# A change to a kernel

A Trainium2 kernel in raw Bass for eight cores. Each change is traced through the code before it is run; then its result is given, and at the end why.

## The inputs

From the reference program:

~~~python
D_MODEL = 2048
BATCH = 4
SEQ = 2048
DEPTH = 1
DEC_BATCH = 128
DEC_SEQ = 8
PAST_LEN = 16384
POOL_WINDOWS = (2, 4, 8, 16)
POOL_MAX = 16
D_POOL = D_MODEL // 2
POOL_GROUP = D_POOL // 4
POOL_OUT_GROUP = D_MODEL // 4
N_HEADS = 8
DK = 128
DV = 256
D_QK = N_HEADS * DK
D_V = N_HEADS * DV
RET_CHUNK = 128
ROPE_BASE = 10000.0
D_FF = 5632
CONV_K = 3
EPS = 1e-6
IN_SPLITS = (D_POOL, D_QK, D_QK, D_V, D_V, D_MODEL, D_MODEL)
N_IN = sum(IN_SPLITS)
def setup_inputs(seed: int = 0) -> dict:
    key = jax.random.key(seed)
    ks = jax.random.split(key, 20)
    f32 = jnp.float32
    nrm = lambda k, s: jax.random.normal(k, s, f32)
    return {
        "x_prompt": nrm(ks[0], (BATCH, SEQ, D_MODEL)),
        "x_sample": nrm(ks[1], (DEC_BATCH, DEC_SEQ, D_MODEL)),
        "state_pool": nrm(ks[2], (DEC_BATCH, POOL_MAX - 1, D_POOL)),
        "state_ret": 0.1 * nrm(ks[3], (DEC_BATCH, N_HEADS, DK, DV)),
        "state_conv": nrm(ks[4], (DEC_BATCH, CONV_K - 1, 2 * D_FF)),
        "g_pre_mix": 1.0 + 0.02 * nrm(ks[5], (D_MODEL,)),
        "w_in": nrm(ks[6], (D_MODEL, N_IN)) * D_MODEL ** -0.5,
        "w_pool": nrm(ks[7], (4, POOL_GROUP, POOL_OUT_GROUP)) * POOL_GROUP ** -0.5,
        "pool_scale": 1.0 + 0.1 * nrm(ks[8], (D_MODEL,)),
        "gn_gain": 1.0 + 0.02 * nrm(ks[9], (D_V,)),
        "w_out": nrm(ks[10], (D_MODEL, D_MODEL)) * D_MODEL ** -0.5,
        "g_post_mix": 1.0 + 0.02 * nrm(ks[11], (D_MODEL,)),
        "g_pre_ffn": 1.0 + 0.02 * nrm(ks[12], (D_MODEL,)),
        "w_up": nrm(ks[13], (D_MODEL, 2 * D_FF)) * D_MODEL ** -0.5,
        "conv_w": nrm(ks[14], (CONV_K, 2 * D_FF)) * CONV_K ** -0.5,
        "conv_b": 0.01 * nrm(ks[15], (2 * D_FF,)),
        "w_down": nrm(ks[16], (D_FF, D_MODEL)) * D_FF ** -0.5,
        "g_post_ffn": 1.0 + 0.02 * nrm(ks[17], (D_MODEL,)),
    }
~~~

## The kernel

This version passes the check below. Parts that the changes do not touch are left out, as marked.

~~~python
from contextlib import ExitStack
import numpy as np
import concourse.bass as bass
import concourse.mybir as mybir
from concourse.bass_utils import run_bass_kernel_spmd
F32 = mybir.dt.float32
BF16 = mybir.dt.bfloat16
AF = mybir.ActivationFunctionType
ALU = mybir.AluOpType
D = 2048
NIN = 11264
DFF = 5632
H = 8
DK = 128
DV = 256
EPS = 1e-6
NJ = 44
NCORES = 8
GAMMA = [1.0 - 2.0 ** (-5.0 - h) for h in range(H)]
GC_P = [g ** 128 for g in GAMMA]
GC_S = [g ** 8 for g in GAMMA]
CTX, SMP = 0, 9
LOOP = [9, 0, 1, 2, 3, 4, 5, 6, 7, 8]
NF = 1154
SUB = [(0, 386), (386, 770), (770, 1154)]
ROW = 1186
NCV = 1184
class Sem:
    def __init__(self, handle):
        self.h = handle
        self.value = {}
        self.count = 0
    def up(self, key=None, n=1):
        self.count += n
        if key is not None:
            self.value[key] = self.count
        return n
    def at(self, key, numbering):
        return self.value.get(key, 0) if numbering else self.value[key]
class Nothing:
    def __getattr__(self, name):
        return lambda *a, **k: self
class Program:
    def __init__(self, engine, numbering):
        self.engine = engine
        self.numbering = numbering
        self.met = {}
    def wait_ge(self, sem, key):
        self.reach(sem, sem.at(key, self.numbering))
    def wait_own(self, sem):
        self.reach(sem, sem.count)
    def reach(self, sem, v):
        if v > self.met.get(sem, 0):
            self.met[sem] = v
            self.engine.wait_ge(sem.h, v)
def bc(ap, pos, n):
    dims = [list(d) for d in ap.ap]
    dims.insert(1 + pos, [0, n])
    return bass.AP(ap.tensor, ap.offset, dims)
def cols_of(ti):
    return (0, 2) if ti == CTX else (2 + 128 * (ti - 1), 2 + 128 * ti)
def hp_steps():
    steps = []
    cast, seq = [0], [0]
    def sample(k):
        for _ in range(k):
            if cast[0] < 16:
                steps.append(("cast", cast[0]))
                cast[0] += 1
            if seq[0] < 16 and cast[0] > min(seq[0] + 2, 15):
                steps.append(("seq", seq[0]))
                seq[0] += 1
                if seq[0] == 16:
                    steps.append(("so", 0))
    for n in range(10):
        steps.append(("qk", n))
        if n >= 1:
            steps.append(("tr", n - 1))
        if n >= 2:
            sample(1)
# ... lines 81 to 112 left out
HP_STEPS = hp_steps()
TA_AFTER = {1: 0, 2: 1, 4: 2, 5: 3, 7: 4, 8: 5, 10: 6, 11: 7, 13: 8, 14: 9}
UNITS = [(0, 0), (0, 1), (1, 0), (1, 1), (2, 0), "h2", (2, 1), (0, 2), (1, 2), (2, 2)]
UNITS += [(u, c) for u in range(3, 2 * NJ) for c in range(3)]
UP_BANKS = [0, 1, 2, 3, 6, 7, 4, 5]
DOWN_GROUPS = [[[0, 1, 2, 3, 4], [5, 6, 7, 8]], [[0, 1, 2], [3, 4, 5], [6, 7, 8]], [[0, 1, 2], [3, 4, 5], [6, 7, 8]],
               [[0, 1, 2], [3], [4], [5], [6], [7], [8]]]
def ot_bank(n):
    return 4 if n == 0 else 3 if n >= 8 else 2
def down_slot(i):
    return (i + 10) % 16
def build_program():
    nc = bass.Bass("TRN2", target_bir_lowering=False)
    def din(name, shape):
        return nc.dram_tensor(name, list(shape), F32, kind="ExternalInput").ap()
    def dout(name, shape):
        return nc.dram_tensor(name, list(shape), F32, kind="ExternalOutput").ap()
# ... lines 130 to 133 left out
    sr = din("sr", [16, H, DK, DV])
# ... lines 135 to 151 left out
    x1d = nc.dram_tensor("x1d", [9, 128, D], F32).ap()
    fgd = nc.dram_tensor("fgd", [9, 128, 1536], F32).ap()
# ... lines 154 to 159 left out
    nr_s = dout("nr_s", [16, H, DK, DV])
    es = ExitStack()
    with es:
        A = {}
        def place(base, limit, *parts):
            o = base
            for name, nbytes in parts:
                A[name] = o
                o += (nbytes + 31) // 32 * 32
            assert o <= limit, (parts[0][0], o, limit)
            return o
        B_HT, B_MT, B_MISC, B_W, B_F, TOTAL = 0, 40960, 77888, 143936, 209472, 212800
# ... lines 172 to 177 left out
        place(A["G"], B_F, ("x0", 8192), ("x1", 8192), ("x2", 8192))
        place(B_MISC, B_W, ("t1", 2048), ("t2", 2048), ("cs", 5120), ("htok", 28672), ("kp", 14336), ("cs0", 3584),
              ("xa0", 4096), ("xa1", 4096))
        place(A["htok"], B_W, ("mask0", 2048), ("mask1", 2048), ("u", 5120), ("zT", 4640), ("Rf", 2048), ("Rbf", 1024),
              ("qk0", 1024), ("qk1", 1024), ("qkT0", 1024), ("qkT1", 1024), ("v0", 1024), ("v1", 1024), ("vS", 1024),
              ("STm0", 512), ("STm1", 512), ("kpp0", 512), ("kpp1", 512), ("kS", 512), ("on0", 1024), ("on1", 1024),
              ("uo", 1024), ("bands", 2560), ("wpool", 2048), ("qTm", 8192), ("st", 8192), ("Rb", 4096),
              ("kppm", 1024), ("spare", 544))
        place(A["st"], B_W, ("sret", 4 * NF), ("sr", 4 * NF), ("sa", 4 * NF))
        place(B_MISC, B_W, ("bx0", 8192), ("bx1", 8192), ("yg", 8192), ("bb0", 4096), ("bb1", 4096), ("GB", 8192))
        place(B_W - 16384, B_W, ("UT", 16384))
        place(B_MT, B_W, ("actT", NJ * 2304))
        place(B_W, B_F, ("UP", 24576), ("ur0", 4 * ROW), ("ur1", 4 * ROW), ("ur2", 4 * ROW), ("cv0", 4 * NCV),
# ... lines 191 to 196 left out
        arena = es.enter_context(nc.sbuf_tensor("arena", [128, TOTAL // 4], F32))
        ps = es.enter_context(nc.psum_tensor("ps", [128, 4096], F32))
        def V(name, nbytes, dt=F32, pat=None, boff=0, **kw):
            o = A[name] + boff
            ap = arena[:, o // 4:(o + nbytes) // 4]
            if dt == BF16:
                ap = ap.bitcast(BF16)
            if pat:
                ap = ap.rearrange(pat, **kw)
            return ap
        def PSf(b0, nb=1):
            return ps[:, b0 * 512:(b0 + nb) * 512]
        def PSb(b0, nb=1):
            return ps[:, b0 * 512:(b0 + nb) * 512].bitcast(BF16)
        def PH(half):
            return ps[:, half * 256:(half + 1) * 256]
        def S(name):
            return Sem(es.enter_context(nc.semaphore(name)))
        p_tr, p_k, p_M, p_qk, p_v, p_u, p_R, p_att, p_g, p_out, p_h2, p_up, p_dn = map(S, (
            "p_tr", "p_k", "p_M", "p_qk", "p_v", "p_u", "p_R", "p_att", "p_g", "p_out", "p_h2", "p_up", "p_dn"))
        v_nrm, v_hT, v_rot0, v_M, v_rot, v_st, v_gn, v_uo, v_m, v_b, v_h2, v_cv, v_dn = map(S, (
            "v_nrm", "v_hT", "v_rot0", "v_M", "v_rot", "v_st", "v_gn", "v_uo", "v_m", "v_b", "v_h2", "v_cv", "v_dn"))
        a_nrm, a_M, a_v, a_u, a_kpp, a_T, a_st, a_gn, a_z, a_cast, a_sg, a_b, a_cv, a_gl, a_dn = map(S, (
            "a_nrm", "a_M", "a_v", "a_u", "a_kpp", "a_T", "a_st", "a_gn", "a_z", "a_cast", "a_sg", "a_b", "a_cv",
            "a_gl", "a_dn"))
# ... lines 222 to 224 left out
        d_x = [S("d_x%d" % i) for i in range(3)]
        d_wk = [[S("d_wk%d_%d" % (b, h)) for h in range(2)] for b in range(2)]
        d_qk = [S("d_qk%d" % i) for i in range(2)]
        d_v = [S("d_v%d" % i) for i in range(2)]
        d_g = [S("d_g%d" % i) for i in range(6)]
        d_mask = [S("d_mask%d" % i) for i in range(2)]
        d_st = [S("d_st%d" % i) for i in range(4)]
        d_sto = [S("d_sto%d" % i) for i in range(4)]
        d_wo = [S("d_wo%d" % i) for i in range(16)]
        d_bx = [S("d_bx%d" % i) for i in range(2)]
        d_x1 = [S("d_x1%d" % i) for i in range(2)]
        d_ut = [S("d_ut%d" % i) for i in range(2)]
        d_up = [S("d_up%d" % i) for i in range(3)]
        d_dn = [S("d_dn%d" % i) for i in range(16)]
# ... lines 239 to 257 left out
        rowmask = tab[:, 64:80]
# ... lines 259 to 265 left out
        WK = [V(("QK", "Vw")[b], 16384, BF16, "p (k n) -> p k n", k=16) for b in range(2)]
        QK = V("QK", 16384, BF16, "p (k n) -> p k n", k=16)
        Vw = V("Vw", 16384, BF16, "p (k n) -> p k n", k=16)
        Uw = V("Uw", 8192, BF16, "p (k n) -> p k n", k=16)
        G = [V("G", 4096, BF16, "p (k n) -> p k n", boff=4096 * i, k=16) for i in range(6)]
        WO = V("WO", 65536, BF16, "p (k n) -> p k n", k=16)
# ... lines 272 to 285 left out
        qkT = [V("qkT%d" % i, 1024, BF16, "p (h n) -> p h n", h=4) for i in range(2)]
# ... lines 287 to 290 left out
        kS = V("kS", 512, BF16, "p (h n) -> p h n", h=2)
        on = [V("on%d" % i, 1024, BF16) for i in range(2)]
        onS = V("kppm", 1024, BF16)
        uo = V("uo", 1024)
        bands = V("bands", 1024, BF16, "p (b n) -> p b n", b=4)
        bandh = V("bands", 512, BF16, "p (a n) -> p a n", boff=1024, a=2)
        spb = V("bands", 1024, BF16, "p (a n) -> p a n", boff=1536, a=2)
        wpool = V("wpool", 2048, BF16, "p (k n) -> p k n", k=2)
        qTm = V("qTm", 8192, BF16, "p (h n) -> p h n", h=2)
        Rs = [V("st", 2048, F32, "p (h v) -> p h v", boff=2048 * i, h=2) for i in range(4)]
        Rb = [V("Rb", 1024, BF16, "p (h v) -> p h v", boff=1024 * i, h=2) for i in range(4)]
        kppm = [V("kppm", 512, BF16, "p (h n) -> p h n", boff=512 * i, h=2) for i in range(2)]
        sret, sgr, sga = (V(nm, 4 * NF) for nm in ("sret", "sr", "sa"))
        bx = [V("bx%d" % i, 8192) for i in range(2)]
        yg = V("yg", 8192)
        bb = [V("bb%d" % i, 4096, BF16) for i in range(2)]
        GB = V("GB", 8192)
        UT = [V("UT", 8192, BF16, "p (k n) -> p k n", boff=8192 * i, k=16) for i in range(2)]
        UP = [V("UP", 8192, BF16, "p (k n) -> p k n", boff=8192 * i, k=16) for i in range(3)]
# ... lines 310 to 313 left out
        DS = [V("hT", 4096, BF16, "p (k n) -> p k n", boff=4096 * i, k=4) for i in range(10)]
        DS += [V("UP", 4096, BF16, "p (k n) -> p k n", boff=4096 * i, k=4) for i in range(6)]
        GD = V("GD", 8192)
# ... lines 317 to 319 left out
        dx = [V("dx%d" % i, 8192) for i in range(2)]
        def flat(ap):
            return ap.rearrange("p k n -> p (k n)")
        def xsrc(ti):
            if ti == SMP:
                return xs
            return xall[(7 + ti) * 128:(8 + ti) * 128, :]
        def is_smp(n):
            return 1 if n == 0 else 0
        def gate_no(fc, wh, c):
            return 12 * fc + 3 * wh + c
        def tensor_program(e, w):
            freed = {}
            def claim(*halves):
                for hf in halves:
                    for dep in freed.get(hf, ()):
                        w.wait_ge(*dep)
            def release(halves, *deps):
                for hf in halves:
                    freed[hf] = deps
            def transpose_x(idx):
                pb = 4 + 2 * (idx % 2)
                src = htok[idx] if idx < 7 else xa[idx % 2]
                w.wait_ge(a_nrm, ("h", idx))
                claim(*range(2 * pb, 2 * pb + 4))
                pv = PSb(pb, 2)
                for kc in range(16):
                    ins = e.transpose(out=pv[:, kc * 128:(kc + 1) * 128], in_=src[:, kc * 128:(kc + 1) * 128],
                                      identity=identb)
                ins.then_inc(p_tr.h, p_tr.up(idx))
                release(range(2 * pb, 2 * pb + 4), (v_hT, idx))
            def k_proj(blk, t):
                bank = (7 * blk + t) % 4
                w.wait_ge(v_hT, t)
                claim(2 * bank, 2 * bank + 1)
                for kc in range(16):
                    w.wait_ge(d_wk[blk][kc // 8], "all")
                    ins = e.matmul(PSf(bank), lhsT=hT0[:, kc, t * 128:(t + 1) * 128], rhs=WK[blk][:, kc, :],
                                   start=(kc == 0), stop=(kc == 15))
                ins.then_inc(p_k.h, p_k.up((blk, t)))
                release((2 * bank, 2 * bank + 1), (v_rot0, (blk, t)))
# ... lines 361 to 383 left out
            for hp in range(4):
                for step, n in HP_STEPS:
# ... lines 386 to 440 left out
                    elif step == "o":
                        w.wait_ge(v_st, ("S", hp, n))
                        w.wait_ge(a_v, (hp, n))
                        w.wait_ge(a_st, rbf_key)
                        claim(10, 11)
                        for h in range(2):
                            e.matmul(PH(10 + h), lhsT=STm[n % 2][:, h, :], rhs=vb[n % 2][:, h * 256:(h + 1) * 256],
                                     start=True, stop=False)
                            ins = e.matmul(PH(10 + h), lhsT=qkT[n % 2][:, h, :], rhs=Rbf[:, h, :], start=False,
                                           stop=True)
                        ins.then_inc(p_att.h, p_att.up(("o", hp, n)))
                        release((10, 11), (a_gn, (hp, n)))
                        w.wait_ge(a_kpp, (hp, n))
                        claim(12, 13)
                        for h in range(2):
                            ins = e.matmul(PH(12 + h), lhsT=kpp[n % 2][:, h, :], rhs=vb[n % 2][:, h * 256:(h + 1) * 256],
                                           start=True, stop=True)
                        ins.then_inc(p_att.h, p_att.up(("kv", hp, n)))
                        release((12, 13), (v_st, ("R", hp, n)))
                        rbf_key = ("R", hp, n)
                    elif step == "z":
# ... lines 462 to 465 left out
                        for cc in range(2):
# ... lines 467 to 476 left out
                            else:
                                e.matmul(pz[:, cc, :], lhsT=u[ti][:, ch], rhs=bands[:, 0 if ti == 1 else 1, :],
                                         start=True, stop=False)
                                ins = e.matmul(pz[:, cc, :], lhsT=u[ti - 1][:, ch], rhs=bands[:, 2, :], start=False,
                                               stop=True)
                        ins.then_inc(p_att.h, p_att.up(("z", hp, n)))
                        release((6, 7), (a_z, (hp, n)))
                    elif step == "ot":
# ... lines 485 to 489 left out
                        for c in range(4):
                            ins = e.transpose(out=pv[:, c * 128:(c + 1) * 128], in_=src[:, c * 128:(c + 1) * 128],
                                              identity=identb)
                        ins.then_inc(p_att.h, p_att.up(("ot", hp, n)))
                        release((2 * ob, 2 * ob + 1), (a_T, ("ot", hp, n)))
                    elif step == "sv":
                        w.wait_ge(v_st, ("S", hp, 0))
                        w.wait_ge(a_v, (hp, 0))
                        claim(14, 15)
                        for h in range(2):
                            ins = e.matmul(PH(14 + h), lhsT=STm[0][:, h, :], rhs=vS[:, h * 256:(h + 1) * 256],
                                           start=(h == 0), stop=False, skip_group_check=True)
                        ins.then_inc(p_att.h, p_att.up(("sv", hp)))
                    elif step == "seq":
                        s = n
                        w.wait_ge(v_st, ("qTm", hp))
                        w.wait_ge(a_cast, (hp, s))
                        for h in range(2):
                            ins = e.matmul(PH(14 + h), lhsT=qTm[:, h, s * 128:(s + 1) * 128], rhs=Rb[s % 4][:, h, :],
                                           start=False, stop=(s == 15), skip_group_check=True)
                        ins.then_inc(p_att.h, p_att.up(("qR", hp, s)))
                        w.wait_ge(v_st, ("km", hp, s))
                        claim(8, 9)
                        for h in range(2):
                            ins = e.matmul(PH(8 + h), lhsT=kppm[s % 2][:, h, :], rhs=vS[:, h * 256:(h + 1) * 256],
                                           start=True, stop=True)
                        ins.then_inc(p_att.h, p_att.up(("skv", hp, s)))
                        release((8, 9), (v_st, ("Rs", hp, s)))
                    elif step == "so":
# ... lines 519 to 547 left out
            def transpose_h2(t):
                pb = 4 * (t % 2)
                nr = 2 if t == CTX else 128
                w.wait_ge(a_b, ("xb", t))
                claim(*range(2 * pb, 2 * pb + 4))
                pv = PSb(pb, 2)
                for kc in range(16):
                    ins = e.transpose(out=pv[:, kc * 128:kc * 128 + nr], in_=bb[t % 2][0:nr, kc * 128:(kc + 1) * 128],
                                      identity=identb[0:nr, 0:nr])
                ins.then_inc(p_h2.h, p_h2.up(t))
                release(range(2 * pb, 2 * pb + 4), (v_h2, t))
# ... lines 559 to 615 left out
        RD = D ** -0.5
        def scalar_program(e, w):
# ... lines 618 to 642 left out
            def deviation(hp, n):
                b = gns[n % 2]
                w.wait_ge(v_gn, ("var", hp, n))
                e.activation(out=b[:, 16:18], in_=b[:, 16:18], func=AF.Sqrt, scale=1.0, bias=0.0).then_inc(
                    a_gn.h, a_gn.up(("sd", hp, n)))
            def normalise(hp, n, half):
                w.wait_ge(v_gn, ("rs", hp, n))
                dst = onS if n == 0 else on[n % 2]
                b = gns[n % 2]
                for h in range(2):
                    e.activation(out=dst[:, h * 256:(h + 1) * 256], in_=PH(half + h), func=AF.Identity,
                                 scale=b[:, 16 + h:17 + h], bias=b[:, 18 + h:19 + h]).then_inc(
                        a_gn.h, a_gn.up((hp, n)))
            for hp in range(4):
                for step, n in HP_STEPS:
                    ti = LOOP[n] if isinstance(n, int) and n < 10 else None
                    if step == "vb":
                        w.wait_ge(p_v, (hp, n))
                        e.copy(out=vS if n == 0 else vb[n % 2], in_=PSf(1)).then_inc(a_v.h, a_v.up((hp, n)))
                    elif step == "u":
                        w.wait_ge(p_u, (hp, n))
                        e.copy(out=u[ti], in_=PH(4)).then_inc(a_u.h, a_u.up((hp, n)))
                    elif step == "R":
                        w.wait_ge(v_st, ("R0", hp))
                        e.copy(out=Rbf, in_=Rf).then_inc(a_st.h, a_st.up(("R0", hp)))
                    elif step == "tr":
                        w.wait_ge(v_rot, (hp, n))
                        dst = kS if n == 0 else kpp[n % 2]
                        for h in range(2):
                            e.activation(out=dst[:, h, :], in_=qk[n % 2][:, 2 + h, :], func=AF.Copy,
                                         scale=zeta[:, is_smp(n), 2 * hp + h:2 * hp + h + 1]).then_inc(
                                a_kpp.h, a_kpp.up((hp, n)))
                        w.wait_ge(p_att, ("tr", hp, n))
                        e.copy(out=qkT[n % 2], in_=PH(6).bitcast(BF16).rearrange("p (h n) -> p h n", h=4)).then_inc(
                            a_T.h, a_T.up(("tr", hp, n)))
                    elif step == "o":
                        deviation(hp, n)
                        if n < 9:
                            w.wait_ge(v_st, ("R", hp, n))
                            e.copy(out=Rbf, in_=Rf).then_inc(a_st.h, a_st.up(("R", hp, n)))
                        normalise(hp, n, 10)
                    elif step == "so":
                        deviation(hp, 0)
                        normalise(hp, 0, 14)
                    elif step == "z":
                        w.wait_ge(p_att, ("z", hp, n))
                        c0, c1 = cols_of(ti)
                        e.copy(out=zT[:, :, c0:c1], in_=PH(6).rearrange("p (c n) -> p c n", c=2)[:, :, 0:c1 - c0]
                               ).then_inc(a_z.h, a_z.up((hp, n)))
                    elif step == "ot":
                        w.wait_ge(p_att, ("ot", hp, n))
                        c0, c1 = cols_of(ti)
                        pv = PH(2 * ot_bank(n)).bitcast(BF16).rearrange("p (c n) -> p c n", c=4)
                        e.copy(out=mT[:, 4 * hp:4 * hp + 4, c0:c1], in_=pv[:, :, 128 - (c1 - c0):128]).then_inc(
                            a_T.h, a_T.up(("ot", hp, n)))
                    elif step == "cast":
                        w.wait_ge(d_st[n % 4], (hp, n))
                        if n >= 4:
                            w.wait_ge(p_att, ("qR", hp, n - 4))
                        e.copy(out=Rb[n % 4], in_=Rs[n % 4]).then_inc(a_cast.h, a_cast.up((hp, n)))
                    elif step == "g":
                        fc, wh, c = n
                        c0, c1 = SUB[c]
                        bank = (0, 1, 2, 7)[gate_no(fc, wh, c) % 4]
                        if fc == 0 and wh == 0 and c == 0:
                            for b in range(4):
                                w.wait_ge(d_sto[b], (hp, 12 + b))
                            w.wait_ge(v_st, ("Rs", hp, 15))
                            w.wait_own(a_gn)
                            w.wait_own(a_cast)
                        if c == 0 and fc > 0:
                            w.wait_ge(v_m, ("m", hp, fc - 1))
                        w.wait_ge(p_g, (hp, fc, wh, c))
# ... lines 716 to 746 left out
            def gelu(j):
                w.wait_ge(v_cv, ("c", 2 * j + 1))
                e.activation(out=cv[(2 * j + 1) % 3], in_=cv[(2 * j + 1) % 3], func=AF.Gelu_apprx_tanh).then_inc(
                    a_gl.h, a_gl.up(j))
            k = 0
            for item in UNITS:
# ... lines 753 to 769 left out
                if c == 0:
                    e.copy(out=uu[:, 0:386], in_=pb[:, 0:386]).then_inc(a_cv.h, a_cv.up())
                    e.activation(out=cc[:, 0:384], in_=pb[:, 2:386], func=AF.Identity, scale=w2, bias=bb_).then_inc(
                        a_cv.h, a_cv.up((un, c)))
# ... lines 774 to 808 left out
        def vector_program(e, w):
            def root(idx):
                rs = stat[:, 2 * idx + 1:2 * idx + 2]
                w.wait_ge(a_nrm, ("sd", idx))
                e.reciprocal(out=rs, in_=rs).then_inc(v_nrm.h, v_nrm.up(idx))
            def evict_x(idx):
                pb = 4 + 2 * (idx % 2)
                c0 = (idx if idx < 7 else LOOP[idx - 7]) * 128
                w.wait_ge(p_tr, idx)
                e.tensor_tensor(out=(hT0 if idx < 7 else hT)[:, :, c0:c0 + 128],
                                in0=PSb(pb, 2).rearrange("p (k n) -> p k n", k=16), in1=bc(gT[:, 0, :], 1, 128),
                                op=ALU.mult).then_inc(v_hT.h, v_hT.up(idx))
            def turn(src, cs, sem):
                w.wait_own(sem)
                e.tensor_tensor(out=V("t1", 2048, F32, "p (g d) -> p g d", g=8),
                                in0=src.rearrange("p (g d) -> p g d", g=8), in1=bc(cs[:, 0:64], 0, 8),
                                op=ALU.mult).then_inc(sem.h, sem.up())
                sv = src.rearrange("p (h d) -> p h d", h=4)
                sinb = bc(cs[:, 64:128], 0, 4)
                e.scalar_tensor_tensor(out=t2[:, :, 0:64], in0=sv[:, :, 64:128], scalar=-1.0, in1=sinb, op0=ALU.mult,
                                       op1=ALU.mult).then_inc(sem.h, sem.up())
                e.tensor_tensor(out=t2[:, :, 64:128], in0=sv[:, :, 0:64], in1=sinb, op=ALU.mult).then_inc(
                    sem.h, sem.up())
                w.wait_own(sem)
            def rotary0(blk, t):
                w.wait_ge(p_k, (blk, t))
                turn(PSf((7 * blk + t) % 4), cs0[:, t, :], v_rot0)
                e.tensor_tensor(out=t1, in0=t1, in1=t2, op=ALU.add).then_inc(v_rot0.h, v_rot0.up())
                w.wait_own(v_rot0)
                e.tensor_tensor(out=kp[t][:, blk * 512:(blk + 1) * 512].rearrange("p (h d) -> p h d", h=4), in0=t1,
                                in1=bc(dtab[:, t, 4 * blk:4 * blk + 4], 1, 128), op=ALU.mult).then_inc(
                    v_rot0.h, v_rot0.up((blk, t)))
# ... lines 841 to 854 left out
            for fc in range(16):
# ... lines 856 to 858 left out
                e.tensor_scalar(out=Mall[:, 2:4, fc * 256:(fc + 1) * 256],
                                in0=PSf(2 * (fc % 2) + 1).rearrange("p (q n) -> p q n", q=2),
                                scalar1=gT[:, 0, fc:fc + 1], scalar2=None, op0=ALU.mult).then_inc(
                    v_M.h, v_M.up(fc))
                if fc in TA_AFTER:
                    evict_x(7 + TA_AFTER[fc])
            def stats(hp, n, key, half):
                b = gns[n % 2]
                w.wait_ge(p_att, key)
                if gn_last[n % 2] is not None:
                    w.wait_ge(a_gn, gn_last[n % 2])
                gn_last[n % 2] = (hp, n)
                w.wait_own(v_gn)
                for h in range(2):
                    e.bn_stats(out=b[:, 6 * h:6 * h + 6], in_=PH(half + h)).then_inc(v_gn.h, v_gn.up())
                w.wait_own(v_gn)
                for h in range(2):
                    e.bn_aggr(out=b[:, 12 + 2 * h:14 + 2 * h], in_=b[:, 6 * h:6 * h + 6]).then_inc(v_gn.h, v_gn.up())
                w.wait_own(v_gn)
                mv = b[:, 12:16].rearrange("p (h c) -> p h c", c=2)
                e.tensor_tensor(out=b[:, 16:18], in0=mv[:, :, 1], in1=epsd[:, is_smp(n), 2 * hp:2 * hp + 2],
                                op=ALU.add).then_inc(v_gn.h, v_gn.up(("var", hp, n)))
            def scales(hp, n):
                b = gns[n % 2]
                mv = b[:, 12:16].rearrange("p (h c) -> p h c", c=2)
                w.wait_ge(a_gn, ("sd", hp, n))
                e.reciprocal(out=b[:, 16:18], in_=b[:, 16:18]).then_inc(v_gn.h, v_gn.up())
                w.wait_own(v_gn)
                e.scalar_tensor_tensor(out=b[:, 18:20], in0=mv[:, :, 0], scalar=-1.0, in1=b[:, 16:18], op0=ALU.mult,
                                       op1=ALU.mult).then_inc(v_gn.h, v_gn.up(("rs", hp, n)))
# ... lines 889 to 892 left out
            w.wait_ge(p_tr, 16)
            e.memset(qTm, 0.0).then_inc(v_st.h, v_st.up("zero"))
            w.wait_ge(d_cs, "all")
            for hp in range(4):
                for step, n in HP_STEPS:
# ... lines 898 to 905 left out
                    elif step == "u" and n in (0, 9):
                        w.wait_ge(a_u, (hp, n))
                        if (hp, n) != (0, 0):
                            w.wait_ge(d_np, (hp, 0) if n == 9 else (hp - 1, 9))
                        e.tensor_copy(out=uo, in_=PH(4)).then_inc(v_uo.h, v_uo.up((hp, n)))
                    elif step == "R":
                        w.wait_ge(p_R, hp)
                        if hp > 0:
                            w.wait_ge(d_nr, hp - 1)
                        w.wait_own(v_st)
                        e.tensor_copy(out=Rf, in_=PSf(6).rearrange("p (h v) -> p h v", h=2)).then_inc(
                            v_st.h, v_st.up(("R0", hp)))
                    elif step == "tr" and n == 0:
                        w.wait_ge(a_T, ("tr", hp, 0))
                        w.wait_ge(v_st, "zero")
                        for h in range(2):
                            base = qTm[:, h, :]
                            diag = bass.AP(base.tensor, base.offset, [list(base.ap[0]), [136, 16], [1, 8]])
                            e.tensor_copy(out=diag, in_=qkT[0][:, h, :].rearrange("p (s c) -> p s c", s=16)).then_inc(
                                v_st.h, v_st.up(("qTm", hp)))
                    elif step == "sc":
                        w.wait_ge(p_att, ("sc", hp, n))
                        w.wait_ge(d_mask[hp % 2], hp)
                        e.tensor_tensor(out=STm[n % 2], in0=PH(6).rearrange("p (h n) -> p h n", h=2),
                                        in1=mask[hp % 2][:, is_smp(n)], op=ALU.mult).then_inc(
                            v_st.h, v_st.up(("S", hp, n)))
                    elif step == "o":
                        stats(hp, n, ("o", hp, n), 10)
                        w.wait_ge(p_att, ("kv", hp, n))
                        w.wait_ge(a_st, ("R", hp, n - 1) if n > 1 else ("R0", hp))
                        w.wait_ge(v_st, ("R", hp, n - 1) if n > 1 else ("R0", hp))
                        for h in range(2):
                            e.scalar_tensor_tensor(out=Rf[:, h, :], in0=Rf[:, h, :], scalar=GC_P[2 * hp + h],
                                                   in1=PH(12 + h), op0=ALU.mult, op1=ALU.add).then_inc(
                                v_st.h, v_st.up(("R", hp, n)))
                        scales(hp, n)
                    elif step == "cast":
                        w.wait_ge(a_kpp, (hp, 0))
                        if n >= 2:
                            w.wait_ge(p_att, ("skv", hp, n - 2))
                        elif hp > 0:
                            w.wait_own(v_m)
                        e.tensor_scalar(out=kppm[n % 2], in0=kS, scalar1=rowmask[:, n:n + 1], scalar2=None,
                                        op0=ALU.mult).then_inc(v_st.h, v_st.up(("km", hp, n)))
                    elif step == "seq":
                        w.wait_ge(p_att, ("skv", hp, n))
                        w.wait_ge(a_cast, (hp, n))
                        for h in range(2):
                            e.scalar_tensor_tensor(out=Rs[n % 4][:, h, :], in0=Rs[n % 4][:, h, :],
                                                   scalar=GC_S[2 * hp + h], in1=PH(8 + h), op0=ALU.mult,
                                                   op1=ALU.add).then_inc(v_st.h, v_st.up(("Rs", hp, n)))
                    elif step == "so":
                        stats(hp, 0, ("qR", hp, 15), 14)
                        scales(hp, 0)
                    elif step == "g" and n[1] == 0:
                        fc, wh, c = n
                        c0, c1 = SUB[c]
                        bank = (0, 1, 2, 7)[gate_no(fc, wh, c) % 4]
                        w.wait_ge(a_sg, (hp, fc, 0, c))
# ... lines 965 to 991 left out
            def evict_h2(t):
                pb = 4 * (t % 2)
                nr = 2 if t == CTX else 128
                c0, c1 = cols_of(t)
                w.wait_ge(p_h2, t)
                e.tensor_tensor(out=h2T[:, :, c0:c1], in0=PSb(pb, 2).rearrange("p (k n) -> p k n", k=16)[:, :, 0:nr],
                                in1=bc(gT[:, 1, :], 1, nr), op=ALU.mult).then_inc(v_h2.h, v_h2.up(t))
            w.wait_own(v_m)
            w.wait_own(v_gn)
            w.wait_own(v_st)
            w.wait_own(v_rot)
            w.wait_ge(d_np, "all")
# ... lines 1004 to 1025 left out
            def history(un):
                jidx = un // 2 + NJ * (un % 2)
                w.wait_own(v_cv)
                e.tensor_copy(out=ur[un % 3][:, 1026:1186].rearrange("p (s c) -> p s c", s=16)[:, :, 0:2],
                              in_=scT[:, jidx, 0:32].rearrange("p (s c) -> p s c", s=16)).then_inc(
                    v_cv.h, v_cv.up(("h", un)))
# ... lines 1032 to 1105 left out
            def gates(hp, i):
                if hp > 0 or i >= 6:
                    w.wait_ge(p_g, (hp, (i - 6) // 3, (i - 6) % 3, 2) if i >= 6 else
                              (hp - 1, (i + 6) // 3, (i + 6) % 3, 2))
                e.dma_start(out=flat(G[i % 6]), in_=wg_in[hp, i]).then_inc(d_g[i % 6].h, d_g[i % 6].up((hp, i), 16))
            def load_qk(hp, h):
                w.wait_ge(p_qk, (hp - 1, 9)) if hp else w.wait_ge(p_k, (0, 6))
                e.dma_start(out=flat(QK)[:, h * 4096:(h + 1) * 4096], in_=wqk_in[hp, h]).then_inc(
                    d_qk[h].h, d_qk[h].up(hp, 16))
            def load_v(hp, h):
                w.wait_ge(p_v, (hp - 1, 9)) if hp else w.wait_ge(p_k, (1, 6))
                e.dma_start(out=flat(Vw)[:, h * 4096:(h + 1) * 4096], in_=wv_in[hp, h]).then_inc(
                    d_v[h].h, d_v[h].up(hp, 16))
            def load_u(hp):
                if hp:
                    w.wait_ge(p_u, (hp - 1, 9))
                e.dma_start(out=flat(Uw), in_=wu_in[hp]).then_inc(d_u.h, d_u.up(hp, 16))
            def load_wo(kc):
                if kc < 4:
                    w.wait_ge(p_qk, (3, 9))
                elif kc < 8:
                    w.wait_ge(p_v, (3, 9))
                elif kc < 10:
                    w.wait_ge(p_u, (3, 9))
                else:
                    w.wait_ge(p_g, (3, (kc - 4) // 3, (kc - 4) % 3, 2))
                e.dma_start(out=WO[:, kc, :], in_=wo_in[kc]).then_inc(d_wo[kc].h, d_wo[kc].up("all", 16))
# ... lines 1133 to 1171 left out
            def load_up(j):
                if j < 2:
                    w.wait_ge(v_m, ("m", 3, 3))
                    e.dma_start(out=flat(UT[j]), in_=wup_in[j]).then_inc(d_ut[j].h, d_ut[j].up(j, 16))
                    return
                if j < 5:
                    w.wait_ge(p_out, 9)
                else:
                    w.wait_ge(p_up, (2 * (j - 3) + 1, 2))
                e.dma_start(out=flat(UP[(j - 2) % 3]), in_=wup_in[j]).then_inc(
                    d_up[(j - 2) % 3].h, d_up[(j - 2) % 3].up(j, 16))
            def load_down(i):
                slot = down_slot(i)
                if i < 6:
                    w.wait_ge(p_up, (2 * (41 + i // 2) + 1, 2))
                elif i < 16:
                    w.wait_ge(p_up, (2 * NJ - 1, 2))
                else:
                    w.wait_ge(p_dn, ("pc", i - 16))
                e.dma_start(out=flat(DS[slot]), in_=wdn_in[i // 11, i % 11]).then_inc(
                    d_dn[slot].h, d_dn[slot].up(i, 16))
# ... lines 1193 to 1196 left out
        def sync_program(e, w):
            def load_x(idx):
                src = xall[idx * 128:(idx + 1) * 128, :] if idx < 7 else xsrc(LOOP[idx - 7])
                if idx >= 3:
                    w.wait_ge(a_nrm, ("h", idx - 3))
                e.dma_start(out=xf[idx % 3], in_=src).then_inc(d_x[idx % 3].h, d_x[idx % 3].up(idx, 16))
# ... lines 1203 to 1206 left out
            e.dma_start(out=cs0, in_=cs_in[0:7].rearrange("t p c -> p t c")).then_inc(d_cs0.h, d_cs0.up("all", 16))
            e.dma_start(out=cst[:, 0, :], in_=cs_in[16]).then_inc(d_cs.h, d_cs.up(None, 16))
            e.dma_start(out=cst[:, 1:10, :], in_=cs_in[7:16].rearrange("t p c -> p t c")).then_inc(
                d_cs.h, d_cs.up("all", 16))
            for idx in range(3, 17):
                load_x(idx)
            e.dma_start(out=np_s[:, 0:7, :], in_=spraw[:, 8:15, :]).then_inc(d_misc.h, d_misc.up("all", 16))
            w.wait_ge(p_M, (15, 1))
            e.dma_start(out=mask[0], in_=mask_in[0].rearrange("p (a h n) -> p a h n", a=2, h=2)).then_inc(
                d_mask[0].h, d_mask[0].up(0, 16))
            def load_state(hp, s):
                if hp > 0 and s < 4:
                    w.wait_ge(v_m, ("m", hp - 1, 3))
                if s >= 4:
                    w.wait_ge(d_sto[s % 4], (hp, s - 4))
                e.dma_start(out=Rs[s % 4], in_=sr[s, 2 * hp:2 * hp + 2].rearrange("h d v -> d h v")).then_inc(
                    d_st[s % 4].h, d_st[s % 4].up((hp, s), 16))
            for hp in range(4):
                if hp < 3:
                    if hp > 0:
                        w.wait_ge(v_st, ("S", hp - 1, 9))
                    e.dma_start(out=mask[(hp + 1) % 2],
                                in_=mask_in[hp + 1].rearrange("p (a h n) -> p a h n", a=2, h=2)).then_inc(
                        d_mask[(hp + 1) % 2].h, d_mask[(hp + 1) % 2].up(hp + 1, 16))
                for s in range(4):
                    load_state(hp, s)
                w.wait_ge(v_uo, (hp, 0))
                e.dma_start(out=np_s[:, 7:15, hp * 256:(hp + 1) * 256], in_=uo).then_inc(
                    d_np.h, d_np.up((hp, 0), 16))
                for s in range(16):
                    w.wait_ge(v_st, ("Rs", hp, s))
                    e.dma_start(out=nr_s[s, 2 * hp:2 * hp + 2].rearrange("h d v -> d h v"), in_=Rs[s % 4]).then_inc(
                        d_sto[s % 4].h, d_sto[s % 4].up((hp, s), 16))
                    if s >= 1 and s + 3 < 16:
                        load_state(hp, s + 3)
                w.wait_ge(v_uo, (hp, 9))
                e.dma_start(out=np_p[:, hp * 256:(hp + 1) * 256], in_=uo[113:128, :]).then_inc(
                    d_np.h, d_np.up((hp, 9), 16))
                w.wait_ge(v_st, ("R", hp, 9))
                e.dma_start(out=nr_p[2 * hp:2 * hp + 2].rearrange("h d v -> d h v"), in_=Rf).then_inc(
                    d_nr.h, d_nr.up(hp, 16))
            d_np.value["all"] = d_np.count
            def load_bx(t):
                nr = 2 if t == CTX else 128
                if t >= 2:
                    w.wait_ge(a_b, ("xb", t - 2))
                    if t >= 3:
                        w.wait_ge(d_x1[t % 2], t - 2)
                e.dma_start(out=bx[t % 2][0:nr, :], in_=xsrc(t)[128 - nr:128, :]).then_inc(
                    d_bx[t % 2].h, d_bx[t % 2].up(t, 16))
# ... lines 1257 to 1273 left out
            def load_final(t):
                if t >= 2:
                    w.wait_ge(d_y[t % 2], t - 2)
                elif t == 1:
                    w.wait_ge(p_dn, ("pc", 31))
                else:
                    w.wait_ge(d_nc, "all")
                w.wait_ge(d_x1[(t + 1) % 2], t + 1)
                e.dma_start(out=dx[t % 2], in_=x1d[t]).then_inc(d_dx[t % 2].h, d_dx[t % 2].up(t, 16))
                w.wait_ge(d_fg[t % 3], 18 + t)
                e.dma_start(out=fx[t % 2][:, 0:1536], in_=fgd[t]).then_inc(d_fx[t % 2].h, d_fx[t % 2].up(t, 16))
# ... lines 1285 to 1308 left out
        def _(e):
            tensor_program(e, Program(e, False))
        @block.scalar
        def _(e):
            scalar_program(e, Program(e, False))
        @block.vector
        def _(e):
            vector_program(e, Program(e, False))
        @block.gpsimd
        def _(e):
            gpsimd_program(e, Program(e, False))
        @block.sync
        def _(e):
            sync_program(e, Program(e, False))
    return nc
_NC_CACHE = {}
# ... lines 1325 to 1328 left out
    rowmask = (r[:, None] // 8 == np.arange(16)[None, :]).astype(np.float64)
# ... lines 1330 to 1342 left out
def _bands(pos0):
    W = (2, 4, 8, 16)
# ... lines 1345 to 1363 left out
def _cs_table(pos):
    half = DK // 2
    theta = (np.float32(10000.0) ** (-np.arange(half, dtype=np.float32) / np.float32(half))).astype(np.float32)
    ang = pos.astype(np.float32)[:, None] * theta[None, :]
    return np.concatenate([np.cos(ang), np.sin(ang)], axis=1).astype(np.float32)
def _rows_by_partition(w):
    return w.reshape(16, 128, w.shape[1]).transpose(1, 0, 2)
def kernel(x_prompt, x_sample, state_pool, state_ret, state_conv,
# ... lines 1372 to 1374 left out
    A_ = lambda a: np.ascontiguousarray(np.asarray(a, dtype=f32))
# ... lines 1376 to 1425 left out
        bands, bandh = band_cache[half]
# ... lines 1427 to 1441 left out
    R = res.results
# ... lines 1443 to 1464 left out
~~~

## The check

Each version is built for the chip and then run in the instruction-level simulator with its race detector on. The run must end, and the outputs must be finite and agree with the reference within bounds. A version can fail by a data race, a semaphore race, a deadlock, NaN or inf, wrong values, a read of memory that it has not written, or a refusal by the build. The simulator fills memory that was never written with NaN and refuses most reads of bytes that still belong to an earlier tile.

## Change 1, to the kernel above

~~~diff
--- before.py
+++ after.py
@@ -67,11 +67,17 @@
             if cast[0] < 16:
                 steps.append(("cast", cast[0]))
                 cast[0] += 1
-            if seq[0] < 16 and cast[0] > min(seq[0] + 2, 15):
+                if cast[0] % 4 == 0:
+                    steps.append(("qR", cast[0] // 4 - 1))
+            if seq[0] < 16 and cast[0] >= min(4 * (seq[0] // 4) + 4, 16):
+                if seq[0] == 0:
+                    steps.extend([("km", 0), ("km", 1)])
                 steps.append(("seq", seq[0]))
+                if seq[0] < 14:
+                    steps.append(("km", seq[0] + 2))
                 seq[0] += 1
-                if seq[0] == 16:
-                    steps.append(("so", 0))
+        if seq[0] == 16 and ("so", 0) not in steps:
+            steps.append(("so", 0))
     for n in range(10):
         steps.append(("qk", n))
         if n >= 1:
@@ -117,6 +123,8 @@
 UP_BANKS = [0, 1, 2, 3, 6, 7, 4, 5]
 DOWN_GROUPS = [[[0, 1, 2, 3, 4], [5, 6, 7, 8]], [[0, 1, 2], [3, 4, 5], [6, 7, 8]], [[0, 1, 2], [3, 4, 5], [6, 7, 8]],
                [[0, 1, 2], [3], [4], [5], [6], [7], [8]]]
+def seq_no(k):
+    return 4 * (k % 4) + k // 4
 def ot_bank(n):
     return 4 if n == 0 else 3 if n >= 8 else 2
 def down_slot(i):
@@ -181,7 +189,7 @@
         place(A["htok"], B_W, ("mask0", 2048), ("mask1", 2048), ("u", 5120), ("zT", 4640), ("Rf", 2048), ("Rbf", 1024),
               ("qk0", 1024), ("qk1", 1024), ("qkT0", 1024), ("qkT1", 1024), ("v0", 1024), ("v1", 1024), ("vS", 1024),
               ("STm0", 512), ("STm1", 512), ("kpp0", 512), ("kpp1", 512), ("kS", 512), ("on0", 1024), ("on1", 1024),
-              ("uo", 1024), ("bands", 2560), ("wpool", 2048), ("qTm", 8192), ("st", 8192), ("Rb", 4096),
+              ("uo", 1024), ("bands", 2560), ("wpool", 2048), ("qTm", 2048), ("st", 14336), ("Rb", 4096),
               ("kppm", 1024), ("spare", 544))
         place(A["st"], B_W, ("sret", 4 * NF), ("sr", 4 * NF), ("sa", 4 * NF))
         place(B_MISC, B_W, ("bx0", 8192), ("bx1", 8192), ("yg", 8192), ("bb0", 4096), ("bb1", 4096), ("GB", 8192))
@@ -228,8 +236,8 @@
         d_v = [S("d_v%d" % i) for i in range(2)]
         d_g = [S("d_g%d" % i) for i in range(6)]
         d_mask = [S("d_mask%d" % i) for i in range(2)]
-        d_st = [S("d_st%d" % i) for i in range(4)]
-        d_sto = [S("d_sto%d" % i) for i in range(4)]
+        d_st = [S("d_st%d" % i) for i in range(7)]
+        d_sto = [S("d_sto%d" % i) for i in range(7)]
         d_wo = [S("d_wo%d" % i) for i in range(16)]
         d_bx = [S("d_bx%d" % i) for i in range(2)]
         d_x1 = [S("d_x1%d" % i) for i in range(2)]
@@ -296,8 +304,8 @@
         bandh = V("bands", 512, BF16, "p (a n) -> p a n", boff=1024, a=2)
         spb = V("bands", 1024, BF16, "p (a n) -> p a n", boff=1536, a=2)
         wpool = V("wpool", 2048, BF16, "p (k n) -> p k n", k=2)
-        qTm = V("qTm", 8192, BF16, "p (h n) -> p h n", h=2)
-        Rs = [V("st", 2048, F32, "p (h v) -> p h v", boff=2048 * i, h=2) for i in range(4)]
+        qTm = V("qTm", 2048, BF16, "p (h n) -> p h n", h=2)
+        Rs = [V("st", 2048, F32, "p (h v) -> p h v", boff=2048 * i, h=2) for i in range(7)]
         Rb = [V("Rb", 1024, BF16, "p (h v) -> p h v", boff=1024 * i, h=2) for i in range(4)]
         kppm = [V("kppm", 512, BF16, "p (h n) -> p h n", boff=512 * i, h=2) for i in range(2)]
         sret, sgr, sga = (V(nm, 4 * NF) for nm in ("sret", "sr", "sa"))
@@ -500,14 +508,18 @@
                             ins = e.matmul(PH(14 + h), lhsT=STm[0][:, h, :], rhs=vS[:, h * 256:(h + 1) * 256],
                                            start=(h == 0), stop=False, skip_group_check=True)
                         ins.then_inc(p_att.h, p_att.up(("sv", hp)))
+                    elif step == "qR":
+                        w.wait_ge(v_st, ("qTm", hp))
+                        w.wait_ge(a_cast, (hp, 4 * n + 3))
+                        for h in range(2):
+                            for g in range(4):
+                                s = seq_no(4 * n + g)
+                                ins = e.matmul(PH(14 + h)[32 * g:32 * g + 32, :], lhsT=qTm[:, h, s * 32:(s + 1) * 32],
+                                               rhs=Rb[g][:, h, :], start=False, stop=(n == 3), skip_group_check=True,
+                                               tile_position=(0, 32 * g))
+                        ins.then_inc(p_att.h, p_att.up(("qR", hp, n)))
                     elif step == "seq":
                         s = n
-                        w.wait_ge(v_st, ("qTm", hp))
-                        w.wait_ge(a_cast, (hp, s))
-                        for h in range(2):
-                            ins = e.matmul(PH(14 + h), lhsT=qTm[:, h, s * 128:(s + 1) * 128], rhs=Rb[s % 4][:, h, :],
-                                           start=False, stop=(s == 15), skip_group_check=True)
-                        ins.then_inc(p_att.h, p_att.up(("qR", hp, s)))
                         w.wait_ge(v_st, ("km", hp, s))
                         claim(8, 9)
                         for h in range(2):
@@ -696,17 +708,17 @@
                         e.copy(out=mT[:, 4 * hp:4 * hp + 4, c0:c1], in_=pv[:, :, 128 - (c1 - c0):128]).then_inc(
                             a_T.h, a_T.up(("ot", hp, n)))
                     elif step == "cast":
-                        w.wait_ge(d_st[n % 4], (hp, n))
+                        w.wait_ge(d_st[n % 7], (hp, n))
                         if n >= 4:
-                            w.wait_ge(p_att, ("qR", hp, n - 4))
-                        e.copy(out=Rb[n % 4], in_=Rs[n % 4]).then_inc(a_cast.h, a_cast.up((hp, n)))
+                            w.wait_ge(p_att, ("qR", hp, n // 4 - 1))
+                        e.copy(out=Rb[n % 4], in_=Rs[n % 7]).then_inc(a_cast.h, a_cast.up((hp, n)))
                     elif step == "g":
                         fc, wh, c = n
                         c0, c1 = SUB[c]
                         bank = (0, 1, 2, 7)[gate_no(fc, wh, c) % 4]
                         if fc == 0 and wh == 0 and c == 0:
-                            for b in range(4):
-                                w.wait_ge(d_sto[b], (hp, 12 + b))
+                            for s in range(9, 16):
+                                w.wait_ge(d_sto[s % 7], (hp, s))
                             w.wait_ge(v_st, ("Rs", hp, 15))
                             w.wait_own(a_gn)
                             w.wait_own(a_cast)
@@ -920,8 +932,9 @@
                         w.wait_ge(v_st, "zero")
                         for h in range(2):
                             base = qTm[:, h, :]
-                            diag = bass.AP(base.tensor, base.offset, [list(base.ap[0]), [136, 16], [1, 8]])
-                            e.tensor_copy(out=diag, in_=qkT[0][:, h, :].rearrange("p (s c) -> p s c", s=16)).then_inc(
+                            diag = bass.AP(base.tensor, base.offset, [list(base.ap[0]), [128, 4], [40, 4], [1, 8]])
+                            e.tensor_copy(out=diag, in_=qkT[0][:, h, :].rearrange("p (g s c) -> p g s c", g=4, s=4)
+                                          ).then_inc(
                                 v_st.h, v_st.up(("qTm", hp)))
                     elif step == "sc":
                         w.wait_ge(p_att, ("sc", hp, n))
@@ -939,23 +952,23 @@
                                                    in1=PH(12 + h), op0=ALU.mult, op1=ALU.add).then_inc(
                                 v_st.h, v_st.up(("R", hp, n)))
                         scales(hp, n)
-                    elif step == "cast":
+                    elif step == "km":
                         w.wait_ge(a_kpp, (hp, 0))
                         if n >= 2:
                             w.wait_ge(p_att, ("skv", hp, n - 2))
                         elif hp > 0:
                             w.wait_own(v_m)
-                        e.tensor_scalar(out=kppm[n % 2], in0=kS, scalar1=rowmask[:, n:n + 1], scalar2=None,
+                        e.tensor_scalar(out=kppm[n % 2], in0=kS, scalar1=rowmask[:, seq_no(n):seq_no(n) + 1], scalar2=None,
                                         op0=ALU.mult).then_inc(v_st.h, v_st.up(("km", hp, n)))
                     elif step == "seq":
                         w.wait_ge(p_att, ("skv", hp, n))
                         w.wait_ge(a_cast, (hp, n))
                         for h in range(2):
-                            e.scalar_tensor_tensor(out=Rs[n % 4][:, h, :], in0=Rs[n % 4][:, h, :],
+                            e.scalar_tensor_tensor(out=Rs[n % 7][:, h, :], in0=Rs[n % 7][:, h, :],
                                                    scalar=GC_S[2 * hp + h], in1=PH(8 + h), op0=ALU.mult,
                                                    op1=ALU.add).then_inc(v_st.h, v_st.up(("Rs", hp, n)))
                     elif step == "so":
-                        stats(hp, 0, ("qR", hp, 15), 14)
+                        stats(hp, 0, ("qR", hp, 3), 14)
                         scales(hp, 0)
                     elif step == "g" and n[1] == 0:
                         fc, wh, c = n
@@ -1215,12 +1228,12 @@
             e.dma_start(out=mask[0], in_=mask_in[0].rearrange("p (a h n) -> p a h n", a=2, h=2)).then_inc(
                 d_mask[0].h, d_mask[0].up(0, 16))
             def load_state(hp, s):
-                if hp > 0 and s < 4:
+                if hp > 0 and s < 7:
                     w.wait_ge(v_m, ("m", hp - 1, 3))
-                if s >= 4:
-                    w.wait_ge(d_sto[s % 4], (hp, s - 4))
-                e.dma_start(out=Rs[s % 4], in_=sr[s, 2 * hp:2 * hp + 2].rearrange("h d v -> d h v")).then_inc(
-                    d_st[s % 4].h, d_st[s % 4].up((hp, s), 16))
+                if s >= 7:
+                    w.wait_ge(d_sto[s % 7], (hp, s - 7))
+                e.dma_start(out=Rs[s % 7], in_=sr[seq_no(s), 2 * hp:2 * hp + 2].rearrange("h d v -> d h v")).then_inc(
+                    d_st[s % 7].h, d_st[s % 7].up((hp, s), 16))
             for hp in range(4):
                 if hp < 3:
                     if hp > 0:
@@ -1228,17 +1241,17 @@
                     e.dma_start(out=mask[(hp + 1) % 2],
                                 in_=mask_in[hp + 1].rearrange("p (a h n) -> p a h n", a=2, h=2)).then_inc(
                         d_mask[(hp + 1) % 2].h, d_mask[(hp + 1) % 2].up(hp + 1, 16))
-                for s in range(4):
+                for s in range(7):
                     load_state(hp, s)
                 w.wait_ge(v_uo, (hp, 0))
                 e.dma_start(out=np_s[:, 7:15, hp * 256:(hp + 1) * 256], in_=uo).then_inc(
                     d_np.h, d_np.up((hp, 0), 16))
                 for s in range(16):
                     w.wait_ge(v_st, ("Rs", hp, s))
-                    e.dma_start(out=nr_s[s, 2 * hp:2 * hp + 2].rearrange("h d v -> d h v"), in_=Rs[s % 4]).then_inc(
-                        d_sto[s % 4].h, d_sto[s % 4].up((hp, s), 16))
-                    if s >= 1 and s + 3 < 16:
-                        load_state(hp, s + 3)
+                    e.dma_start(out=nr_s[seq_no(s), 2 * hp:2 * hp + 2].rearrange("h d v -> d h v"), in_=Rs[s % 7]).then_inc(
+                        d_sto[s % 7].h, d_sto[s % 7].up((hp, s), 16))
+                    if s >= 1 and s + 6 < 16:
+                        load_state(hp, s + 6)
                 w.wait_ge(v_uo, (hp, 9))
                 e.dma_start(out=np_p[:, hp * 256:(hp + 1) * 256], in_=uo[113:128, :]).then_inc(
                     d_np.h, d_np.up((hp, 9), 16))
~~~

### Trace

1. The hunks in order.
   - `hp_steps`: "qR" after every fourth cast; `seq` held back to whole groups of four; new "km" steps; "so" moved to the end of `sample`.
   - `seq_no(k) = 4*(k%4) + k//4`.
   - `place`: `qTm` 8192→2048, `st` 8192→14336.
   - `d_st`, `d_sto` 4→7 semaphores; `Rs` 4→7 slots.
   - Tensor: four 32-column matmuls per head in "qR", into halves 14 and 15 (bank 7); `seq` keeps only the state update in bank 4.
   - Scalar: `n % 7`, the qR key becomes `n // 4 - 1`, and "g" waits on `d_sto` for s = 9..15.
   - Vector: new `diag` pattern, "km" instead of "cast", `Rs[n % 7]`, stats key `("qR", hp, 3)`.
   - Sync: 7 slots, `seq_no` in DRAM indices, lookahead 6.

2. Space. Old `qTm`+`st` = 8192+8192 = 16384; new 2048+14336 = 16384. `Rb`, `kppm` and `spare` do not move. Relative to `htok`, summing parts: masks to 4096, u 9216, zT 13856, Rf 15904, Rbf 16928, qk 18976, qkT 21024, v 24096, STm 25120, kpp 26144, kS 26656, on 28704, uo 29728, bands 32288, wpool 34336. New qTm is 34336..36384 and st is 36384..50720. `sret`, `sr`, `sa` take 3×4640 = 13920, ending at 50304, inside st. The end, 56384, is below 56832 (`B_W` − htok). Seven slots of 2048 make 14336. It fits.

3. Schedule by hand. Iteration i makes cast i−1. At i=4, cast[0]=4: "qR 0", "km 0", "km 1", "seq 0", "km 2". At i=5, `5 >= 4`: seq 1, km 3. Seq 4 needs cast[0] ≥ 8, reached at i=8, after "qR 1". Seq k therefore falls in iteration k+4, and seq 15 in iteration 19. The old condition gave seq 0 at i=3, seq 13 at i=16, and seq 15 at i=18. One more iteration is needed. The `sample` calls after the printed eight are in left-out lines, so whether there are 19 cannot be read; this stays a small open risk.

4. Numbering. In "qR" n, s = seq_no(4n+g) = 4g+n. Slot `Rb[g]` holds cast 4n+g, loaded from `sr[seq_no(4n+g)]`, the same sequence. Tokens of s occupy rows 8s..8s+7 = 32g+8n.., so output partitions 32g..32g+31 are right. The diag writes sequence 4a+b at 128a+40b = 32(4a+b)+8b: column 8b of its own 32-wide block. For s=4g+n, b=n and column 8n matches. Largest element is 384+120+7 = 511 of 512. The input rearrangement orders tokens identically. Other columns are zero from `e.memset(qTm, 0.0)`, and every head pair writes the same positions.

5. Accumulation in bank 7. "sv" has start on h=0, which clears the bank's bits over four quadrants; h=1 finds clear bits and overwrites. Both then set their columns in all quadrants. Each qR matmul has `start=False`, so it adds. The Trainium skill's PSUM page says different quadrants of a bank are independent, and that only different row tiles conflict when TensorE writes one bank. All four here use row tile 0 with K=128, at column tiles 0, 32, 64, 96. Output start 32g equals the tile position's column, which the TensorE page requires. M=32 and N=256 fp32 lie within the bank.

6. `Rb` hazards. Can cast 4 overwrite `Rb[0]` under qR 0? It waits on `("qR", hp, 0)`; casts 8 and 12 wait on 1 and 2. The qR waits on `a_cast (hp, 4n+3)`, the last of four in-order copies. For the next head pair, casts 0..3 come behind `normalise(hp, 0, 14)`, which waits on `v_gn`, behind stats' wait on qR 3. Ordered.

7. `qTm` rewrite at the next "tr 0" on Vector: Vector has already waited for `("qR", hp, 3)` in stats, the last reader.

8. `kppm`. Km 0 and 1 at hp>0 keep `wait_own(v_m)`; km n waits on skv n−2, and skv n waits on km n. For n=2, Vector runs seq 0 (waiting on skv 0), then km 2. No cycle. Does `onS`, which shares these bytes, get written before skv 15 reads? Stats now waits on qR 3, earlier in TensorE order than skv 15. But Vector's seq 15 precedes "so" and waits on `("skv", hp, 15)`, so `("rs", hp, 0)` implies both.

9. The waits taken from `seq`: qTm and a_cast before skv. Skv reads kppm, with its km wait, and vS, covered by "sv"'s `a_v` wait earlier on TensorE. Nothing needed was lost.

10. State ring. Loads 0..6 up front; store s, then load s+6 for s=1..9, giving 7..15. Load 7 waits on `d_sto[0]` key 0; load 15 waits on `d_sto[1]` key 8. Cast n needs load n, hence Rs(n−6), which is seq in iteration n−2, before cast n's iteration n+1. First trip: cast 7 (i=8) needs Rs 1 (i=5). Last: cast 15 (i=16) needs Rs 9 (i=13). Each dependency points backwards, so there is no deadlock.

11. DMA semaphores. Two DMAs open on one? Load s+7 follows store s, which follows Rs(s), which waited on the cast, which waited on load s. Store s+7 follows load s+7, which waited on store s. At the head-pair boundary "g" waits s=9..15, slots 2,3,4,5,6,0,1: all seven finals. Next loads wait on `("m", hp-1, 3)`, now for all s<7, which are exactly the slots overlaid by sret/sr/sa.

12. First loads at hp 0. st now covers 36384..42528 additionally, which held `kp` (28672..43008). Before, st already covered the tail of kp[6], cs0 and xa0. Sync waits on `p_M (15, 1)` first; Vector's kp writes precede M. The M matmuls are not shown; if each spans all token tiles, the wait covers kp[3..6] as it did kp[6]. The st end is unchanged, so xa1 overlap is the same.

13. UT at 40448..56832 overlaps st, Rb and kppm; its load waits on `("m", 3, 3)`, behind the gates and so the last qR. Vector's m ends the sr/sa use.

14. Weighing: the numbering, the accumulation and the ring each close. The riskiest new accesses are the column-tiled matmuls into bank 7 (closed by equal start partition, row tile 0 and the sv clear) and the early kp bytes (closed by `w.wait_ge(p_M, (15, 1))`). The hidden `sample` count and the builder's treatment of the tiles leave some doubt. The forecast is a pass.

Verdict before the run: it passes the check (chance of passing: 83 in 100).

### Result

The version passed the check. It also gave the right result on a Trainium2 chip.

## Why change 1 passed

A near version deadlocked:

~~~text
DeadlockException: Deadlock detected!
simulate(): machine quiescent with 5 timeline(s) still parked — deadlock:
  Core 0: PE waits for DVE, DVE waits for PE.
  Core 0: PE is stuck at I-1133 (EventSemaphore, just before kernel.py:522): v_st (Sem118) is 11 and must be >= 14. DVE I-17333 (TensorScalarPtr, kernel.py:957) would add 1, but comes 1 instruction after I-17332, where DVE is stuck; 305 more instructions would add to it.
  Core 0: DVE is stuck at I-17332 (EventSemaphore, just before kernel.py:957): p_att (Sem107) is 14 and must be >= 15. PE I-1135 (Matmult, kernel.py:522) would add 1, but comes 2 instructions after I-1133, where PE is stuck; 301 more instructions would add to it.
[cut]
~~~

From that version to this one (the hunks that bear on the fault; 7 others are left out):

~~~diff
--- before.py
+++ after.py
@@ -71,5 +71,9 @@
                     steps.append(("qR", cast[0] // 4 - 1))
             if seq[0] < 16 and cast[0] >= min(4 * (seq[0] // 4) + 4, 16):
+                if seq[0] == 0:
+                    steps.extend([("km", 0), ("km", 1)])
                 steps.append(("seq", seq[0]))
+                if seq[0] < 14:
+                    steps.append(("km", seq[0] + 2))
                 seq[0] += 1
         if seq[0] == 16 and ("so", 0) not in steps:
@@ -949,5 +953,5 @@
                                 v_st.h, v_st.up(("R", hp, n)))
                         scales(hp, n)
-                    elif step == "cast":
+                    elif step == "km":
                         w.wait_ge(a_kpp, (hp, 0))
                         if n >= 2:
@@ -1225,10 +1229,10 @@
                 d_mask[0].h, d_mask[0].up(0, 16))
             def load_state(hp, s):
-                if hp > 0 and s < 4:
+                if hp > 0 and s < 7:
                     w.wait_ge(v_m, ("m", hp - 1, 3))
-                if s >= 4:
-                    w.wait_ge(d_sto[s % 4], (hp, s - 4))
-                e.dma_start(out=Rs[s % 4], in_=sr[seq_no(s), 2 * hp:2 * hp + 2].rearrange("h d v -> d h v")).then_inc(
-                    d_st[s % 4].h, d_st[s % 4].up((hp, s), 16))
+                if s >= 7:
+                    w.wait_ge(d_sto[s % 7], (hp, s - 7))
+                e.dma_start(out=Rs[s % 7], in_=sr[seq_no(s), 2 * hp:2 * hp + 2].rearrange("h d v -> d h v")).then_inc(
+                    d_st[s % 7].h, d_st[s % 7].up((hp, s), 16))
             for hp in range(4):
                 if hp < 3:
@@ -1245,8 +1249,8 @@
                 for s in range(16):
                     w.wait_ge(v_st, ("Rs", hp, s))
-                    e.dma_start(out=nr_s[seq_no(s), 2 * hp:2 * hp + 2].rearrange("h d v -> d h v"), in_=Rs[s % 4]).then_inc(
-                        d_sto[s % 4].h, d_sto[s % 4].up((hp, s), 16))
-                    if s >= 1 and s + 3 < 16:
-                        load_state(hp, s + 3)
+                    e.dma_start(out=nr_s[seq_no(s), 2 * hp:2 * hp + 2].rearrange("h d v -> d h v"), in_=Rs[s % 7]).then_inc(
+                        d_sto[s % 7].h, d_sto[s % 7].up((hp, s), 16))
+                    if s >= 1 and s + 6 < 16:
+                        load_state(hp, s + 6)
                 w.wait_ge(v_uo, (hp, 9))
                 e.dma_start(out=np_p[:, hp * 256:(hp + 1) * 256], in_=uo[113:128, :]).then_inc(
~~~

The weakest place is the order of Vector's "km" and "seq" steps. On TensorE, `claim(8, 9)` makes skv s wait for `("Rs", hp, s - 1)`. On Vector, km n waits for `("skv", hp, n - 2)`. The new code appends `("km", seq[0] + 2)` directly after `("seq", seq[0])`, so Rs 0 is written before km 3 asks for skv 1.

The near version built km inside "cast", while seq 0 was held back until cast 3. Vector therefore met km 3 before seq 0. The message fits in counts: `v_st` is 11, km 3 would make 12, and the two Rs 0 increments make 14, which PE needs at skv 1. DVE's `p_att` 15 is skv 1 itself, PE I-1135. The message prints no keys, but PE stands before the skv matmul and DVE before the `tensor_scalar` of km, and Rs 0 and km 3 are the first such pair that Vector meets in the wrong order. The rule comes from the code: each engine meets its waits in program order. The kernel before the change ran seq 0 with cast 2, ahead of km 3.

A second cycle, not run, is removed by seven slots. With four, load 7 followed store 4, hence skv 4, which stands behind qR 1 on TensorE, and qR 1 waits for cast 7, which needs load 7. Now `load_state(hp, s + 6)` issues load 7 after store 1.

The trace in hindsight. The forecast was right. Step 10 settled the state ring: its trip "cast 7 (i=8) needs Rs 1 (i=5)" rules out the second cycle, the one through qR 1. Step 8 reached the km order but tested only km 2 against skv 0. It did not name the wait for Rs s−1 that `claim(8, 9)` puts before skv s, which is the other half of the near version's deadlock; step 3's order, with seq 0 ahead of km 3, does satisfy it. Step 3 left the remaining `sample` calls open and step 12 the unseen M matmuls. The passing run settles both for this build, and the chip's right result agrees for the column-tiled matmuls of step 5.

To carry over. When steps of a software pipeline are regrouped, list for each engine the waits hidden in bank claims as well as the printed ones, and run the first trips at which a two-deep buffer refills.
